# A change to a kernel

A Trainium2 kernel in Tile. Each change is traced through the code before it is run; then its result is given, and at the end why.

## The inputs

From the reference program:

~~~python
D_MODEL = 1024
BATCH = 1
SEQ = 512
DEPTH = 2
DA_HEADS = 4
DA_QK_DIM = 64
DA_V_DIM = 2 * DA_QK_DIM
DA_ROT_DIM = DA_QK_DIM // 4
ROPE_THETA = 500000.0
Q_BLOCK = 128
RET_HEADS = 4
RET_QK_DIM = 32
RET_V_DIM = 2 * RET_QK_DIM
RET_THETA = 10000.0
RET_CHUNK = 128
POOL_GROUPS = 4
POOL_DIM = 64
POOL_WINDOWS = (2, 4, 8, 16)
DA_WIDTH = DA_HEADS * DA_V_DIM
RET_WIDTH = RET_HEADS * RET_V_DIM
POOL_WIDTH = POOL_GROUPS * POOL_DIM
MIX_WIDTH = DA_WIDTH + RET_WIDTH + POOL_WIDTH
SPLIT_SIZES = (DA_HEADS * 2 * DA_QK_DIM, DA_HEADS * 2 * DA_QK_DIM, DA_WIDTH,
               RET_HEADS * RET_QK_DIM, RET_HEADS * RET_QK_DIM, RET_WIDTH, RET_WIDTH,
               POOL_WIDTH)
IN_WIDTH = 2560
D_FF = 2816
CONV_WIDTH = 3
EPS = 1e-6
HEAD_DIM = 64
N_HEADS_TOTAL = D_MODEL // HEAD_DIM
N_SB_HEADS = N_HEADS_TOTAL // 4
DIL_GROUPS = ((128, 1), (512, 4), (2048, 16))
N_DIL_GROUPS = len(DIL_GROUPS)
HEADS_PER_GROUP = (N_HEADS_TOTAL - N_SB_HEADS) // N_DIL_GROUPS
def setup_inputs(seed=0):
    out = dict(first_inputs(seed))
    for name, value in second_inputs(seed + 1).items():
        if name != "x":
            out[name + "_2"] = value
    return out
def setup_inputs(seed=0):
    import zlib
    import numpy as np
    out = dict(_drawn_inputs(seed))
    spreads = {}
    factors = {'norm_ffn1_2': 4.159, 'norm_mix_2': 3.731, 'norm_ffn2_2': 4.237}
    for name, (base, spread) in spreads.items():
        noise = np.random.default_rng([zlib.crc32(name.encode()), seed]).standard_normal(out[name].shape)
        drawn = base * np.exp(spread * noise) if base else spread * noise
        out[name] = __import__('jax').numpy.asarray(drawn.astype(out[name].dtype))
    for name, factor in factors.items():
        out[name] = (out[name] * factor).astype(out[name].dtype)
    return out
~~~

## The kernel

This version passes the check below. Parts that the changes do not touch are left out, as marked.

~~~python
import math
from contextlib import ExitStack
import ml_dtypes
import numpy as np
import concourse.bass as bass
import concourse.tile as tile
from concourse import mybir
from concourse._compat import with_exitstack
F32 = mybir.dt.float32
F32R = mybir.dt.float32r
BF = mybir.dt.bfloat16
AF = mybir.ActivationFunctionType
OP = mybir.AluOpType
AX = mybir.AxisListType.X
L = 2
D = 1024
T = 512
NT = T // 128
KD = D // 128
# ... lines 20 to 23 left out
CHUNK = 1024
# ... lines 25 to 28 left out
class Stream:
# ... lines 30 to 32 left out
        self.specs, self.raw, self.parts = [], {}, {}
# ... lines 34 to 38 left out
            t = self.raw_pool.tile([128, CHUNK], F32, name="wraw")
# ... lines 40 to 42 left out
    def split_ahead(self):
        while self.split < len(self.specs) and self.split - self.oldest < self.n_split:
            self.load_ahead()
            t = self.raw.pop(self.split)
            hi = self.split_pool.tile([128, CHUNK], F32R, name="whi")
            lo = self.split_pool.tile([128, CHUNK], F32R, name="wlo")
# ... lines 49 to 53 left out
    def take(self):
# ... lines 55 to 57 left out
        return i, self.parts[i]
    def release(self, i):
        self.done.add(i)
        del self.parts[i]
        while self.oldest in self.done:
# ... lines 63 to 65 left out
class Block:
    def __init__(self, tc, ctx, a, out):
        self.tc, self.nc, self.a, self.out = tc, tc.nc, a, out
        pool = lambda name, bufs=1, **kw: ctx.enter_context(tc.tile_pool(name=name, bufs=bufs, **kw))
        self.const = pool("const")
        self.keep = pool("keep")
        self.small = pool("small", 4)
        self.gains = pool("gains", 2)
        self.sq = pool("sq", 1)
        raw, parts = pool("wraw", 3), pool("wparts", 4)
        self.psum = pool("psum", 4, space=bass.MemoryType.PSUM)
        ctx.enter_context(tc.manual_schedule())
        self.st = Stream(self.nc, raw, parts, 3, 4)
        self.bg, self.credit = [], 0.0
        self.pending, self.clock = [], 0.0
        self.dense_tag = "a"
        self.n_half = 4
    def tick(self, ns):
        self.clock += ns
        while self.pending and self.pending[0][0] <= self.clock:
            self.pending.pop(0)[2]()
        self.credit += ns
        while self.bg and self.credit > 0:
            try:
                self.credit -= next(self.bg[0])
            except StopIteration:
# ... lines 92 to 97 stand in the diff
                pass
        self.credit = 0.0
    def bank(self, tag, name):
        return self.psum.tile([128, 512], F32, name=name, tag=tag)
    def flip(self):
        self.dense_tag = "b" if self.dense_tag == "a" else "a"
    def split_to(self, hi, lo, src, copy_from=None):
        self.nc.scalar.activation(hi, src, AF.Copy)
        self.nc.vector.tensor_sub(lo, src, hi.bitcast(F32))
    def rstd(self, out, ss, n):
        w = ss.shape[-1]
        self.nc.gpsimd.tensor_scalar(out, ss, 1.0 / n, EPS, op0=OP.mult, op1=OP.add)
        self.nc.gpsimd.tensor_tensor(out, out, self.mhalf[:, :w], op=OP.pow)
    def load_gain(self, src):
        g = self.gains.tile([128, D], F32, name="gain")
        self.nc.sync.dma_start(g, bass.AP(tensor=src.tensor, offset=src.offset, ap=[[0, 128], [1, D]]))
        return g
    def mm3a(self, ps, w, h, first, last):
        mm = self.nc.tensor.matmul
        mm(ps, w[0], h[0], start=first, stop=False)
        mm(ps, w[0], h[1], start=False, stop=False)
        mm(ps, w[1], h[0], start=False, stop=last)
    def mm3b(self, ps, h, w, first, last):
        mm = self.nc.tensor.matmul
        mm(ps, h[0], w[0], start=first, stop=False)
        mm(ps, h[0], w[1], start=False, stop=False)
        mm(ps, h[1], w[0], start=False, stop=last)
    def square_sum(self, acc, src, scale=1.0):
        s = self.sq.tile([128, 512], BF, name="sqs")
        self.nc.scalar.activation(s, src, AF.Square, scale=scale, accum_out=acc)
    def x_ready(self, t, n, ss):
        self.square_sum(ss[:, n:n + 1], self.X[:, t, n * 512:(n + 1) * 512])
    def new_h(self):
        self.H = (self.keep.tile([128, KD, T], F32R, name="h_hi"), self.keep.tile([128, KD, T], F32R, name="h_lo"))
    def x_rstd(self, ss):
        r = self.small.tile([128, 2], F32, name="rs")
# ... lines 134 to 136 left out
    def scaled_rows(self, t, r, gain):
        parts = []
        for n in range(2):
            xn = self.small.tile([128, 512], F32, name="xn", bufs=4)
# ... lines 141 to 144 left out
    def to_h(self, t, parts, tag):
        nc = self.nc
        for n in range(2):
            p = self.psum.tile([128, 4, 128], F32, name="ph", tag=tag)
            for j in range(4):
                nc.tensor.transpose(p[:, j, :], parts[n][:, j * 128:(j + 1) * 128], self.ident)
            hi = self.H[0][:, 4 * n:4 * n + 4, t * 128:(t + 1) * 128]
            lo = self.H[1][:, 4 * n:4 * n + 4, t * 128:(t + 1) * 128]
# ... lines 153 to 162 left out
    def fm(self, evacs, halves=False):
        tag = self.dense_tag
        blocks = []
        n = self.n_half if halves else 0
        if halves and n < len(evacs):
            self.fm(evacs[:n], True)
            return self.fm(evacs[n:])
        groups = [evacs] if halves else [[e] for e in evacs]
        for group in groups:
            got = []
            for e in group:
                if not halves:
                    got.append((self.st.take(), self.bank(tag, "pa"), e))
            if halves:
                for h in range(2):
                    self.flush(2 * h + 1)
                    for j, e in enumerate(group):
                        if h == 0:
                            got.append((self.st.take(), self.bank(tag, "pa"), e))
                        (i, w), ps, _ = got[j]
                        c = slice(h * 256, (h + 1) * 256)
                        self.fm_block(ps, w, c, 256)
                        if h == 1:
                            self.st.release(i)
                            got[j][2](ps)
            else:
                for (i, w), ps, e in got:
                    self.fm_block(ps, w, slice(0, 512), 512)
                    self.st.release(i)
                    e(ps)
# ... lines 193 to 197 left out
    def tm(self, nk, width, rows, evac, tag, tail=0):
        per = CHUNK // width
        n_chunks = nk // per
        head = max(0, n_chunks - tail)
        ps = [self.psum.tile([128, width], F32, name="pb", tag=tag) for _ in range(NT)]
        def one(w, k, t):
            j = k % per
            wk = [x[:, j * width:(j + 1) * width] for x in w]
            self.mm3b(ps[t], rows(k, t), wk, k == 0, k == nk - 1)
            self.tick(MM3 * width / 512)
        for c in range(head):
            i, w = self.st.take()
            for k in range(c * per, (c + 1) * per):
                for t in range(NT):
                    one(w, k, t)
            self.st.release(i)
        if head == n_chunks:
            for t in range(NT):
                evac(t, ps[t])
            return
        got = [self.st.take() for _ in range(head, n_chunks)]
        for t in range(NT):
            for c, (i, w) in enumerate(got):
                for k in range((head + c) * per, (head + c + 1) * per):
                    one(w, k, t)
                if t == NT - 1 and c < 1:
                    self.st.release(i)
            evac(t, ps[t])
        for i, w in got[1:]:
            self.st.release(i)
    def finish(self, nk, rows, gain, scale=None, post=None, final=False):
# ... lines 229 to 231 left out
        first, last = self.dense_tag, ("b" if self.dense_tag == "a" else "a")
        ss = [self.small.tile([128, 2], F32, name=f"ss{t}", tag="ss", bufs=8) for t in range(NT)]
        if post is not None:
            y0 = [None] * NT
            ys = [self.small.tile([128, 4], F32, name=f"ys{t}", tag="ss", bufs=8) for t in range(NT)]
        def part0(t, ps):
            if post is None:
                x = self.X[:, t, :512]
                nc.vector.scalar_tensor_tensor(x, ps, scale, x, op0=OP.mult, op1=OP.add)
# ... lines 241 to 244 left out
        def part1(t, ps):
            if post is None:
                x = self.X[:, t, 512:]
                nc.vector.scalar_tensor_tensor(x, ps, scale, x, op0=OP.mult, op1=OP.add)
# ... lines 249 to 253 left out
            def add():
                for n, src in ((0, y0[t]), (1, ps)):
                    x = self.X[:, t, n * 512:(n + 1) * 512]
                    nc.vector.scalar_tensor_tensor(src, src, ys[t][:, 3:4], post[:, n * 512:(n + 1) * 512],
                                                   op0=OP.mult, op1=OP.mult)
                    nc.vector.tensor_add(x, x, src)
                    if n == 0:
                        self.x_ready(t, 0, ss[t])
                normed(t)
            self.later(1600, t, add)
        def normed(t):
            self.x_ready(t, 1, ss[t])
            r = self.x_rstd(ss[t])
            def rows_of_h():
                parts = self.scaled_rows(t, r, gain)
                if final:
                    for n in range(2):
                        nc.sync.dma_start(self.out[0, t * 128:(t + 1) * 128, n * 512:(n + 1) * 512], parts[n])
# ... lines 272 to 278 stand in the diff
        self.dense_tag = last
        self.n_half = 4
        if final:
            self.flush(NT)
    def begin(self, gain):
        nc = self.nc
        self.new_h()
        for t in range(NT):
            nc.sync.dma_start(self.X[:, t], self.a["x"][0, t * 128:(t + 1) * 128])
        rows = {}
        def chain(t):
            ss = self.small.tile([128, 2], F32, name="ss", tag="ss", bufs=8)
            for n in range(2):
                self.x_ready(t, n, ss)
            rows[t] = self.scaled_rows(t, self.x_rstd(ss), gain)
        def turn(t):
            self.to_h(t, rows.pop(t), "b")
# ... lines 296 to 301 left out
    def mlp(self, conv, next_gain, final, post=None):
        nc = self.nc
        hid = (self.phase.tile([128, KF, T], F32R, name="hid_hi"), self.phase.tile([128, KF, T], F32R, name="hid_lo"))
        acts = {}
        def put(f, h):
            nc.scalar.activation(hid[0][:, f], h, AF.Copy)
            nc.vector.tensor_sub(hid[1][:, f], h, hid[0][:, f].bitcast(F32))
        def swiglu(i, ps):
            f, up = divmod(i, 2)
            if not up:
                g = self.phase.tile([128, 512], F32, name="act", bufs=3)
                nc.scalar.activation(g, ps, AF.Silu)
                acts[f] = g
            else:
                g = acts.pop(f)
                nc.vector.tensor_mul(g, g, ps)
                put(f, g)
        def conv_gelu(i, ps):
            f, val = divmod(i, 2)
            cw, cb = conv
            c = self.phase.tile([128, 512], F32, name="cv", tag="act", bufs=3)
            nc.scalar.activation(c, ps, AF.Identity, bias=cb[:, i:i + 1], scale=cw[:, 2, i:i + 1])
            for j, s in ((1, 1), (0, 2)):
                nc.vector.scalar_tensor_tensor(c[:, s:], ps[:, :T - s], cw[:, j, i:i + 1], c[:, s:],
                                               op0=OP.mult, op1=OP.add)
# ... lines 327 to 329 left out
            else:
                g = acts.pop(f)
# ... lines 332 to 334 left out
        self.fm(e[:4], halves=True)
        self.fm(e[4:])
        self.flip()
        rows = lambda k, t: [x[:, k, t * 128:(t + 1) * 128] for x in hid]
        self.finish(KF, rows, next_gain, scale=0.5, post=post, final=final)
    def mlp1(self, l, next_gain, final):
        nc, a = self.nc, self.a
        cw = self.phase.tile([128, 3, 2 * KF], F32, name="cw")
        cb = self.phase.tile([128, 2 * KF], F32, name="cb")
        nc.sync.dma_start(cw, a["conv_w"][l])
        nc.sync.dma_start(cb, a["conv_b"][l])
        post = a["norm_mlp_post"][l]
        self.mlp((cw, cb), next_gain, final, post)
    def ffn(self, l, next_gain, final):
# ... lines 349 to 354 stand in the diff
        nc.vector.stream_shuffle(sh, ps, mask)
        nc.vector.tensor_mul(out, ps, cos)
        nc.gpsimd.tensor_mul(sh, sh, sin)
        nc.gpsimd.tensor_add(out, out, sh)
    ROPE16 = [i ^ 8 if i < 16 else i for i in range(32)]
    ROPE32 = [i ^ 16 for i in range(32)]
    def fm_parts(self, tag, bufs):
        return [self.phase.tile([128, T], F32R, name=f"{tag}_{s}", tag=tag, bufs=bufs) for s in ("hi", "lo")]
    def load_masks(self):
# ... lines 364 to 443 stand in the diff
        units = [(h, t) for h in range(4) for t in range(NT)]
        e, at, rec, o = {}, {}, {}, {}
        def scores(h, t):
            n = 128 * (t + 1)
            q, k = fm[f"q{h}"], fm[f"k{h}"]
            if t == 0:
                rec[h] = self.small.tile([128, NT, 2], F32, name="rec", bufs=3)
            st = self.small.tile([128, 8], F32, name="st")
            es = []
            for m in range(2):
                p = slice(64 * m, 64 * m + 64)
                ps = self.bank(self.bg_tag, "psc")
                d = ps[:, n - 128:n]
                nc.tensor.matmul(d, self.ident_bf, self.causal_qk, start=True, stop=False, skip_group_check=True)
                nc.tensor.matmul(ps[:, :n], q[p, n - 128:n], k[p, :n], start=False, stop=True, skip_group_check=True)
                nc.vector.reduce_max(st[:, m:m + 1], ps[:, :n], axis=AX, negate=True)
                es.append((ps, self.scratch("e")))
            nc.vector.tensor_scalar(st[:, 2:4], st[:, 0:2], 0.125, None, op0=OP.mult)
            for m in range(2):
                ps, x = es[m]
                nc.scalar.activation(x[:, :n], ps[:, :n], AF.Exp, bias=st[:, 2 + m:3 + m], scale=0.125,
                                     accum_out=st[:, 4 + m:5 + m])
            r = rec[h][:, t]
            nc.vector.reciprocal(r, st[:, 4:6])
            nc.vector.scalar_tensor_tensor(st[:, 6:7], r[:, 1:2], st[:, 4:5], neglam, op0=OP.mult, op1=OP.mult)
            x0, x1 = es[0][1], es[1][1]
            nc.vector.scalar_tensor_tensor(x0[:, :n], x1[:, :n], st[:, 6:7], x0[:, :n], op0=OP.mult, op1=OP.add)
            e[h, t] = x0
        def turn(h, t):
            n = 128 * (t + 1)
            x = e.pop((h, t))
            ps = self.bank(self.bg_tag, "pat")
            for b in range(t + 1):
                nc.tensor.transpose(ps[:, b * 128:(b + 1) * 128], x[:, b * 128:(b + 1) * 128], self.ident)
            y = self.scratch("at")
            nc.scalar.activation(y[:, :n], ps[:, :n], AF.Copy)
            at[h, t] = y
        def values(h, t):
            y = at.pop((h, t))
            if t == 0:
                o[h] = self.psum.tile([128, NT, 128], F32, name="po", tag=self.bg_tag)
            for b in range(t + 1):
# ... lines 486 to 494 stand in the diff
            self.rstd(ms[:, 1], ms[:, 0], 128)
            nc.gpsimd.tensor_mul(x, x, ms[:, 1, :, None].to_broadcast([128, NT, 128]))
            return x
        def store(h, x):
# ... lines 499 to 504 stand in the diff
            if i < len(units):
                scores(*units[i])
                yield 1500
            if 1 <= i <= len(units):
                turn(*units[i - 1])
                yield 1500
            if 2 <= i <= len(units) + 1:
                h, t = units[i - 2]
                values(h, t)
                if t == NT - 1:
                    normed[h] = norm(h)
                yield 1500
            if i >= 4:
                h, t = units[i - 4]
                if t == NT - 1:
                    store(h, normed.pop(h))
                    yield 1000
    def split_scaled(self, dst, ps, col):
# ... lines 523 to 561 stand in the diff
            x = self.scratch("rc").rearrange("p (g d) -> p g d", g=8)
            nc.vector.tensor_add(x, ps, st[:, 1, :, None].to_broadcast([128, 8, 64]))
            s = self.scratch("rsq").rearrange("p (g d) -> p g d", g=8)
# ... lines 565 to 586 stand in the diff
                g = 2 * c + s
# ... lines 588 to 618 stand in the diff
        self.neg_tri, self.neg_ones = tri[:, 0], tri[:, 1]
        rope = ph.tile([128, 2, T], F32, name="rope")
        load(rope, a["c_rope16"])
        nc.scalar.preload_act_table_set("natural_log_exp_and_others")
        v = ph.tile([128, NT, 6, 3, 64], F32, name="v")
        nc.gpsimd.memset(v[:, :, :, 1], 1.0)
        v_sb = ph.tile([128, NT, 256], F32, name="v_sb")
        fm = {}
        new_fm = lambda name: ph.tile([128, T], F32, name="fm" + name, tag="fm", bufs=17)
        def dil(name):
            def evac(ps):
                fm[name] = new_fm(name)
                self.rope(fm[name], ps, self.ROPE16, rope[:, 0], rope[:, 1])
            return evac
        def plain(name, scale):
            def evac(ps):
                fm[name] = new_fm(name)
                nc.scalar.activation(fm[name], ps, AF.Copy, scale=scale)
            return evac
        def v_rows(g):
            def rows(k, t):
                return [self.tokens(x[:, k], g, t) for x in self.H]
            return rows
        def to_v(g):
            def evac(t, ps):
                nc.scalar.activation(v[:, t, 2 * g:2 * g + 2, 0::2], ps.rearrange("p (a b d) -> p a b d", a=2, b=2), AF.Copy)
            return evac
        def to_vsb(t, ps):
            nc.scalar.activation(v_sb[:, t], ps, AF.Copy)
        o_dil = (ph.tile([128, 2, T], F32R, name="od_hi"), ph.tile([128, 2, T], F32R, name="od_lo"))
        o_sb = (ph.tile([128, 2, T], F32R, name="os_hi"), ph.tile([128, 2, T], F32R, name="os_lo"))
        tag = self.dense_tag
        self.fm([dil("q0"), dil("q2"), dil("q4"), dil("k0")], halves=True)
        self.fm([dil("k2"), dil("k4")])
# ... lines 653 to 655 left out
        self.fm([dil(n) for n in ("q1", "q3", "q5", "k1", "k3", "k5")])
# ... lines 657 to 661 left out
        self.drain()
# ... lines 663 to 683 left out
        rows = lambda k, t: [x[:, t * 128:(t + 1) * 128] for x in y[k]]
        self.finish(KD, rows, next_gain, scale=1.0, final=final)
# ... lines 686 to 688 left out
    def dilated(self, half, fm, v, o_dil):
        nc = self.nc
        done = {}
        for s in range(2):
# ... lines 693 to 697 left out
            mm = lambda out, lhsT, rhs, first: nc.tensor.matmul(out, lhsT, rhs, start=first, stop=True,
                                                                skip_group_check=True)
            rows = [q[0][:, n * 128:(n + 1) * 128] for n in range(4)]
# ... lines 701 to 750 left out
                    ps = self.psum.tile([128, 4, 128], F32, name="pst", tag=self.bg_tag)
# ... lines 752 to 760 left out
            first = True
            queue = []
            for i in range(len(tiles) + 1):
# ... lines 764 to 766 left out
                if i >= 1:
                    for x, t, g, cols in queue.pop(0):
# ... lines 769 to 771 left out
                        first = False
# ... lines 773 to 777 left out
            lo, hi = slice(0, 64), slice(64, 128)
# ... lines 779 to 785 left out
    def stick(self, fm, v, o_sb):
        nc = self.nc
        mm = lambda out, lhsT, rhs, first: nc.tensor.matmul(out, lhsT, rhs, start=first, stop=True,
                                                            skip_group_check=True)
        for h in range(4):
# ... lines 791 to 807 left out
            yield 7000
            for b in range(NT):
                mm(z[b], self.neg_tri, sp[b], False)
                for b2 in range(b + 1, NT):
                    mm(z[b][:, (b2 - b) * 128:], self.neg_ones, sp[b2], False)
            w = []
            for b in range(NT):
                n = T - 128 * b
                x = self.scratch("sw")
                nc.scalar.activation(x[:, :n], z[b], AF.Exp)
                w.append(x[:, :n])
            yield 5000
            if s == 0:
                po = self.bank(self.bg_tag, "pos")
            for b in range(NT):
                mm(po[p, b * 128:], v[:, b, h * 64:(h + 1) * 64], w[b], b == 0)
            if s == 1:
                self.split_to(o_sb[0][:, c], o_sb[1][:, c], po)
            yield 1000
GAIN = {"mix1": "norm_mix_pre", "mlp1": "norm_mlp_pre", "ffn1": "norm_ffn1_2", "mix2": "norm_mix_2", "ffn2": "norm_ffn2_2"}
@with_exitstack
def body(ctx, tc, a, out, stages):
    nc = tc.nc
    B = Block(tc, ctx, a, out)
    for kind, l in stages:
        B.st.specs += [a["w_" + kind][l, i] for i in range(N_CHUNKS[kind])]
    B.ident = B.const.tile([128, 128], F32, name="ident")
    nc.sync.dma_start(B.ident, a["c_ident"])
    B.mhalf = B.const.tile([128, 8], F32, name="mhalf")
    nc.vector.memset(B.mhalf, -0.5)
    B.X = B.const.tile([128, NT, D], F32, name="X")
    gains = [a[GAIN[kind]][l] for kind, l in stages] + [a["norm_final_2"]]
    B.begin(B.load_gain(gains[0]))
    for i, (kind, l) in enumerate(stages):
        with tc.tile_pool(name=f"ph{i}", bufs=1) as B.phase:
# ... lines 843 to 849 stand in the diff
    c["c_ident"] = np.eye(128, dtype=np.float32)
    q, k = i[:, None], i[None, :]
    masked = lambda ok: np.where(ok, 0.0, NEG)
    causal = masked(k <= q)
    resid = masked((k <= q) & (k % 4 == q % 4))
# ... lines 855 to 861 stand in the diff
        half = rot // 2
        inv = np.float32(theta) ** (-np.arange(0, rot, 2, dtype=np.float32) / np.float32(rot))
        ang = (np.arange(T, dtype=np.float32)[None, :] * inv.astype(np.float32)[:, None]).astype(np.float32)
        cos, sin = np.cos(ang.astype(np.float64)), np.sin(ang.astype(np.float64))
        tab = np.zeros((128, 2, T))
        tab[:, 0] = 1.0
        for p in range(128):
            d = p % head
            if d < rot:
                tab[p, 0] = cos[d % half]
# ... lines 872 to 893 stand in the diff
    return w.reshape(L, KD, 128, n, 128).transpose(0, 3, 2, 1, 4).reshape(L, n, 128, CHUNK)
def tiles_b(w, width):
    per = CHUNK // width
    k, n = w.shape[1] // (128 * per), w.shape[2] // width
    return w.reshape(L, k, per, 128, n, width).transpose(0, 4, 1, 3, 2, 5).reshape(L, n * k, 128, CHUNK)
def arrange(inp):
    a = {}
    for name in ("x", "norm_mix_pre", "norm_mix_post", "lambda_q1", "lambda_k1", "lambda_q2", "lambda_k2",
# ... lines 902 to 915 stand in the diff
    a["w_mlp1"] = np.concatenate([pairs(up[:, :, :FF], up[:, :, FF:]), tiles_b(inp["w_down"], 512)], axis=1)
    for n in ("1", "2"):
        a["w_ffn" + n] = np.concatenate([pairs(inp[f"ffn{n}_w_gate_2"], inp[f"ffn{n}_w_up_2"]),
                                         tiles_b(inp[f"ffn{n}_w_down_2"], 512)], axis=1)
    w = inp["w_in_2"]
    fa, order = tiles_a(w), []
    take = lambda n: order.append(fa[:, n:n + 1])
    for n in (0, 2, 4, 6, 8, 10):
        take(n)
    order += [tiles_b(w[:, :, 1536 + 256 * g:1792 + 256 * g], 256) for g in range(3)]
    for n in (1, 3, 5, 7, 9, 11, 18, 19, 20, 21):
        take(n)
    order.append(tiles_b(w[:, :, 2816:3072], 256))
    for n in range(24, 40):
        take(n)
    both = np.stack([inp["w_proj_dil_2"], inp["w_proj_sb_2"]], axis=1).reshape(L, 2, 2, 128, 4, 2, 128)
    order.append(both.transpose(0, 4, 3, 5, 1, 2, 6).reshape(L, 4, 128, CHUNK))
    a["w_mix2"] = np.concatenate(order + [tiles_b(inp["w_out_2"], 512)], axis=1)
    cw = inp["conv_w"].reshape(L, 3, 2, KF, 128).transpose(0, 4, 1, 3, 2)
    a["conv_w"] = np.ascontiguousarray(cw).reshape(L, 128, 3, 2 * KF)
    cb = inp["conv_b"].reshape(L, 2, KF, 128).transpose(0, 3, 2, 1)
    a["conv_b"] = np.ascontiguousarray(cb).reshape(L, 128, 2 * KF)
    cols = np.zeros((L, 128, 8), np.float32)
    cols[:, :, 0] = inp["diff_subln"]
# ... lines 940 to 946 stand in the diff
    import concourse.bacc as bacc
    from concourse.bass_utils import run_bass_kernel_spmd
    arrays = arrange({k: np.asarray(v) for k, v in inputs.items()})
    nc = bacc.Bacc("TRN2", target_bir_lowering=False, num_devices=1)
    a = {name: nc.dram_tensor(name, x.shape, mybir.dt.from_np(x.dtype), kind="ExternalInput").ap()
         for name, x in arrays.items()}
    out = nc.dram_tensor("out", (1, T, D), F32, kind="ExternalOutput").ap()
    with tile.TileContext(nc) as tc:
# ... lines 955 to 957 left out
~~~

## The check

Each version is built for the chip and then run in the instruction-level simulator with its race detector on. The run must end, and the outputs must be finite and agree with the reference within bounds. A version can fail by a data race, a semaphore race, a deadlock, NaN or inf, wrong values, a read of memory that it has not written, or a refusal by the build. The simulator fills memory that was never written with NaN and refuses most reads of bytes that still belong to an earlier tile. Tile gives a tile its slot at its first write; tiles of one tag take their slots in the order in which the code first writes them, while other ready work may be reordered; a deadlock over slots is found when the kernel is built.

## Change 1, to the kernel above

~~~diff
--- before.py
+++ after.py
@@ -92,6 +92,12 @@
                 self.bg.pop(0)
         if not self.bg:
             self.credit = min(self.credit, 0.0)
+    def until(self, ready):
+        while not ready():
+            try:
+                next(self.bg[0])
+            except StopIteration:
+                self.bg.pop(0)
     def drain(self):
         while self.bg:
             for _ in self.bg.pop(0):
@@ -272,7 +278,7 @@
                 else:
                     self.later(1800 if t < NT - 1 else math.inf, t, lambda: self.to_h(t, parts, first))
             self.later(2300 if post is None else 4300, t, rows_of_h)
-        self.tm(nk, 512, rows, part0, first, tail=2)
+        self.tm(nk, 512, rows, part0, first)
         if not final:
             self.new_h()
         self.tm(nk, 512, rows, part1, last, tail=3 if post is None else 4)
@@ -349,6 +355,8 @@
         self.mlp(None, next_gain, final)
     def scratch(self, name):
         return self.phase.tile([128, 512], F32, name=name, tag="scr", bufs=self.n_scr)
+    def spare(self, name):
+        return self.small.tile([128, 512], F32, name=name, tag="xn", bufs=4)
     def rope(self, out, ps, mask, cos, sin):
         nc = self.nc
         sh = self.scratch("sh")
@@ -364,80 +372,81 @@
         self.bg_tag = "b" if self.dense_tag == "a" else "a"
         w = sum(n for _, n in BF_CONSTS)
         t = self.phase.tile([128, w], BF, name="masks")
-        self.nc.sync.dma_start(t, self.a["c_bf"])
+        self.nc.gpsimd.dma_start(t, self.a["c_bf"])
         at = 0
         for name, width in BF_CONSTS:
             setattr(self, name, t[:, at:at + width])
             at += width
     def mix1(self, l, next_gain, final):
         nc, a, ph = self.nc, self.a, self.phase
-        self.n_scr = 10
+        self.n_scr = 8
         lam_init = 0.8 - 0.6 * math.exp(-0.3 * l)
-        load = nc.sync.dma_start
+        load = nc.gpsimd.dma_start
+        rope_q, rope_k = [[self.scratch(f"rope_{s}{j}") for j in range(2)] for s in "qk"]
+        for src, tabs in (("c_rope_rq", rope_q), ("c_rope_rk", rope_k)):
+            for j in range(2):
+                load(tabs[j], a[src][:, j])
+        rope_da = ph.tile([128, 2, T], F32, name="rope_da")
+        load(rope_da, a["c_rope16"])
+        rope_da = rope_da[:, 0], rope_da[:, 1]
         self.load_masks()
-        rope_da = ph.tile([128, 2, T], F32, name="rope_da", tag="rope")
-        load(rope_da, a["c_rope16"])
-        lams = ph.tile([128, 4, 64], F32, name="lams")
+        lams = self.spare("lams")[:, :256].rearrange("p (a d) -> p a d", a=4)
         for j, name in enumerate(("lambda_q1", "lambda_k1", "lambda_q2", "lambda_k2")):
             s = a[name][l]
             load(lams[:, j], bass.AP(tensor=s.tensor, offset=s.offset, ap=[[0, 128], [1, 64]]))
         cols = ph.tile([128, 8], F32, name="cols")
         load(cols, a["mix_cols"][l])
-        pw = ph.tile([128, 2, 64], F32, name="pw")
-        load(pw, a["pool_w"][l])
-        band = ph.tile([128, 2, 4, 128], F32, name="band")
+        pw = ph.tile([128, 2, 128], F32, name="pw")
+        nc.gpsimd.memset(pw, 0.0)
+        for s in range(2):
+            p = slice(64 * s, 64 * s + 64)
+            load(pw[p, :, p], a["pool_w"][l, p])
+        band = ph.tile([128, 4, 128], F32, name="band")
         load(band, a["c_band"])
-        bprev = ph.tile([128, 4, 16], F32, name="bprev")
-        load(bprev, a["c_bprev"])
-        decay = ph.tile([128, 4, T], F32, name="decay")
-        load(decay, a["c_decay"])
+        bedge = ph.tile([128, 2, 4, 16], F32, name="bedge")
+        load(bedge, a["c_bedge"])
         post = a["norm_mix_post"][l]
         lam = ph.tile([128, 8], F32, name="lam")
-        nc.vector.tensor_mul(lams[:, 0], lams[:, 0], lams[:, 1])
-        nc.vector.tensor_mul(lams[:, 2], lams[:, 2], lams[:, 3])
-        nc.vector.reduce_sum(lam[:, 0:1], lams[:, 0], axis=AX)
-        nc.vector.reduce_sum(lam[:, 1:2], lams[:, 2], axis=AX)
-        nc.scalar.activation(lam[:, 2:4], lam[:, 0:2], AF.Exp)
-        nc.vector.tensor_sub(lam[:, 4:5], lam[:, 3:4], lam[:, 2:3])
-        nc.vector.tensor_scalar(lam[:, 5:6], lam[:, 4:5], -lam_init, None, op0=OP.add)
         neglam = lam[:, 5:6]
-        nc.vector.tensor_scalar(cols[:, 0:1], cols[:, 0:1], 1.0 - lam_init, None, op0=OP.mult)
+        def lambdas():
+            nc.vector.tensor_mul(lams[:, 0], lams[:, 0], lams[:, 1])
+            nc.vector.tensor_mul(lams[:, 2], lams[:, 2], lams[:, 3])
+            nc.vector.reduce_sum(lam[:, 0:1], lams[:, 0], axis=AX)
+            nc.vector.reduce_sum(lam[:, 1:2], lams[:, 2], axis=AX)
+            nc.scalar.activation(lam[:, 2:4], lam[:, 0:2], AF.Exp)
+            nc.vector.tensor_sub(lam[:, 4:5], lam[:, 3:4], lam[:, 2:3])
+            nc.vector.tensor_scalar(lam[:, 5:6], lam[:, 4:5], -lam_init, None, op0=OP.add)
+            nc.vector.tensor_scalar(cols[:, 0:1], cols[:, 0:1], 1.0 - lam_init, None, op0=OP.mult)
         fm = {}
-        mix_da = [self.fm_parts("mda", 8) for _ in range(4)]
-        v_da = ph.tile([128, NT, 512], F32, name="v_da", tag="v_da")
+        mix = {}
+        v_da = ph.tile([128, NT, 512], F32, name="v_da")
         vg = ph.tile([128, NT, 512], F32, name="vg")
         u = ph.tile([128, NT, 256], F32, name="u")
         def to_fm(name, mask, tab):
             def evac(ps):
-                fm[name] = ph.tile([128, T], F32, name="fm" + name, tag="fm", bufs=10)
-                self.rope(fm[name], ps, mask, tab()[:, 0], tab()[:, 1])
+                fm[name] = ph.tile([128, T], F32, name="fm" + name, tag="fm", bufs=7)
+                self.rope(fm[name], ps, mask, *tab)
             return evac
         def to_tm(dst):
             def evac(t, ps):
                 nc.scalar.activation(dst[:, t], ps, AF.Copy)
             return evac
         h_rows = lambda k, t: [x[:, k, t * 128:(t + 1) * 128] for x in self.H]
-        da = lambda n: to_fm(n, self.ROPE16, lambda: rope_da)
-        self.fm([da("q0"), da("k0"), da("q1"), da("k1")], halves=True)
-        self.tm(KD, 512, h_rows, to_tm(v_da), self.dense_tag)
-        fm_order = (("q2", "k2"), ("q3", "k3"))
-        self.bg.append(self.diff_attention(fm, v_da, neglam, cols[:, 0:1], mix_da))
-        for q, k in fm_order:
-            self.fm([da(q), da(k)])
-        rope_r = ph.tile([128, 2, T], F32, name="rope_r", tag="rope")
-        load(rope_r, a["c_rope32"])
-        ret = lambda n: to_fm(n, self.ROPE32, lambda: rope_r)
-        self.fm([ret("qr"), ret("kr")])
-        self.tm(KD, 512, h_rows, to_tm(vg), self.dense_tag)
-        self.tm(KD, 256, h_rows, to_tm(u), self.dense_tag)
-        self.drain()
-        mix_rp = [self.fm_parts("fm", 10) for _ in range(4)]
-        self.bg.append(self.retention(fm, vg, decay, cols[:, 2:4], mix_rp))
-        self.bg.append(self.pooling(u, band, bprev, pw, cols[:, 4:6], mix_rp))
-        self.drain()
+        da = lambda n: to_fm(n, self.ROPE16, rope_da)
+        dense = self.dense_tag
+        self.fm([to_fm("qr", self.ROPE32, rope_q), to_fm("kr", self.ROPE32, rope_k), da("q0"), da("k0")], halves=True)
+        self.tm(KD, 512, h_rows, to_tm(vg), dense)
+        self.bg.append(self.retention(fm, vg, cols[:, 2:4], mix))
+        self.tm(KD, 256, h_rows, to_tm(u), dense)
+        lambdas()
+        self.bg.append(self.pooling(u, band, bedge, pw, cols[:, 4:6], mix))
+        self.tm(KD, 512, h_rows, to_tm(v_da), dense)
+        self.bg.append(self.diff_attention(fm, v_da, neglam, cols[:, 0:1], mix))
+        self.fm([da(n + str(h)) for h in (1, 2, 3) for n in "qk"])
         def rows(k, t):
-            c = slice(t * 128, (t + 1) * 128)
-            return [x[:, c] for x in (mix_da[k] if k < 4 else mix_rp[k - 4])]
+            k = (k + 4) % KD
+            self.until(lambda: k in mix)
+            return [x[:, t * 128:(t + 1) * 128] for x in mix[k]]
         self.finish(KD, rows, next_gain, post=post, final=final)
     def diff_attention(self, fm, v, neglam, gcol, mix):
         nc = self.nc
@@ -486,9 +495,9 @@
                 nc.tensor.matmul(o[h][:, t], y[:, b * 128:(b + 1) * 128], v[:, b, h * 128:(h + 1) * 128],
                                  start=b == 0, stop=b == t)
         def norm(h):
-            x = self.scratch("on").rearrange("p (t d) -> p t d", t=NT)
+            x = self.spare("on").rearrange("p (t d) -> p t d", t=NT)
             nc.vector.tensor_mul(x, o.pop(h), rec[h][:, :, 0:1].to_broadcast([128, NT, 128]))
-            s = self.scratch("osq").rearrange("p (t d) -> p t d", t=NT)
+            s = self.spare("osq").rearrange("p (t d) -> p t d", t=NT)
             nc.gpsimd.tensor_mul(s, x, x)
             ms = self.small.tile([128, 2, NT], F32, name="oms")
             nc.vector.reduce_sum(ms[:, 0], s, axis=AX)
@@ -499,6 +508,7 @@
             ps = self.bank(self.bg_tag, "pot")
             for t in range(NT):
                 nc.tensor.transpose(ps[:, t * 128:(t + 1) * 128], x[:, t], self.ident)
+            mix[h] = self.fm_parts("mix", 16)
             self.split_scaled(mix[h], ps, gcol)
         normed = {}
         for i in range(len(units) + 4):
@@ -523,39 +533,50 @@
         nc = self.nc
         nc.scalar.activation(dst[0], ps, AF.Identity, bias=0.0, scale=col)
         nc.vector.scalar_tensor_tensor(dst[1], ps, col, dst[0].bitcast(F32), op0=OP.mult, op1=OP.subtract)
-    def retention(self, fm, vg, decay, gcols, mix):
-        nc = self.nc
+    def retention(self, fm, vg, gcols, mix):
+        nc = self.nc
+        mm = nc.tensor.matmul
+        q, k = fm["qr"], fm["kr"]
         sg = vg[:, :, 256:]
         nc.scalar.activation(sg, sg, AF.Silu)
-        o = [self.psum.tile([128, 2, 4, 64], F32, name=f"pr{j}", tag=self.bg_tag) for j in range(2)]
-        q, k = fm["qr"], fm["kr"]
-        units = [(h, b) for h in range(4) for b in range(NT)]
-        sd, opened = {}, set()
-        def scores(h, b):
+        kt = self.scratch("kt")
+        ps = self.bank(self.bg_tag, "pkt")
+        for b in range(NT):
+            nc.tensor.transpose(ps[:, b * 128:(b + 1) * 128], k[:, b * 128:(b + 1) * 128], self.ident)
+        nc.scalar.activation(kt, ps, AF.Copy)
+        yield 1500
+        sd = []
+        for h in range(4):
             p = slice(32 * h, 32 * h + 32)
-            n = T - 128 * b
-            ps = self.bank(self.bg_tag, "prs")
-            nc.tensor.matmul(ps[:, :n], k[p, b * 128:(b + 1) * 128], q[p, b * 128:], start=True, stop=True)
-            x = self.scratch("sd")
-            nc.vector.tensor_mul(x[:, :n], ps[:, :n], decay[:, h, :n])
-            sd[h, b] = x
-        def values(h, b):
-            x = sd.pop((h, b))
-            for t in range(b, NT):
-                j = t // 2
-                nc.tensor.matmul(o[j][:, t % 2, h], x[:, (t - b) * 128:(t - b + 1) * 128],
-                                 vg[:, b, h * 64:(h + 1) * 64], start=j not in opened, stop=b == t,
-                                 skip_group_check=True)
-                opened.add(j)
-        for i in range(len(units) + 1):
-            if i < len(units):
-                scores(*units[i])
-            if i >= 1:
-                values(*units[i - 1])
-            yield 1000
+            ps = self.psum.tile([128, NT, 128], F32, name="prs", tag=self.bg_tag)
+            for b in range(NT):
+                c = slice(b * 128, (b + 1) * 128)
+                mm(ps[:, b], k[p, c], q[p, c], start=True, stop=True)
+            x = self.spare("sd").rearrange("p (b t) -> p b t", b=NT)
+            nc.vector.tensor_mul(x, ps, self.keep_kq[:, None, :].to_broadcast([128, NT, 128]))
+            sd.append(x)
+            yield 1500
+        state = self.phase.tile([128, 2, 4, 64], F32, name="state")
+        nc.gpsimd.memset(state, 0.0)
+        pst = self.psum.tile([128, 4, 64], F32, name="pst", tag=self.bg_tag)
         xs = []
         for j in range(2):
-            ps = o[j].rearrange("p t h d -> p (t h) d")
+            o = self.psum.tile([128, 2, 4, 64], F32, name="pr", tag=self.bg_tag)
+            for t in (2 * j, 2 * j + 1):
+                for h in range(4):
+                    mm(o[:, t % 2, h], sd[h][:, t], vg[:, t, h * 64:(h + 1) * 64],
+                       start=t % 2 == 0 and h == 0, stop=t == 0, skip_group_check=True)
+                if t > 0:
+                    mm(o[:, t % 2], q[:, t * 128:(t + 1) * 128], state[:, t % 2], start=False, stop=True,
+                       skip_group_check=True)
+                if t < NT - 1:
+                    mm(pst, kt[:, t * 128:(t + 1) * 128], vg[:, t, :256], start=t == 0, stop=True,
+                       skip_group_check=True)
+                    for h in range(4):
+                        p = slice(32 * h, 32 * h + 32)
+                        nc.vector.tensor_copy(state[p, (t + 1) % 2, h], pst[p, h])
+                yield 2500
+            ps = o.rearrange("p t h d -> p (t h) d")
             st = self.small.tile([128, 4, 8], F32, name="rst", bufs=2)
             nc.vector.reduce_sum(st[:, 0], ps, axis=AX, negate=True)
             nc.vector.tensor_scalar(st[:, 1], st[:, 0], 1.0 / 64, None, op0=OP.mult)
@@ -565,22 +586,25 @@
             nc.gpsimd.tensor_mul(s, x, x)
             nc.vector.reduce_sum(st[:, 2], s, axis=AX)
             self.rstd(st[:, 3], st[:, 2], 64)
-            y = self.scratch("rn")
-            nc.gpsimd.tensor_mul(y.rearrange("p (t c) -> p t c", t=2), x.rearrange("p (t h) d -> p t (h d)", t=2),
+            nc.gpsimd.tensor_mul(s.rearrange("p (t h) d -> p t (h d)", t=2), x.rearrange("p (t h) d -> p t (h d)", t=2),
                                  sg[:, 2 * j:2 * j + 2])
-            y = y.rearrange("p (g d) -> p g d", g=8)
-            nc.vector.tensor_mul(y, y, st[:, 3, :, None].to_broadcast([128, 8, 64]))
+            y = self.scratch("rn").rearrange("p (g d) -> p g d", g=8)
+            nc.gpsimd.tensor_mul(y, s, st[:, 3, :, None].to_broadcast([128, 8, 64]))
             xs.append(y)
-            yield 1000
+            yield 2500
+        yield 5000
         for c in range(2):
             ps = self.bank(self.bg_tag, "prt")
             for t in range(NT):
                 src = xs[t // 2][:, 4 * (t % 2) + 2 * c:4 * (t % 2) + 2 * c + 2]
                 nc.tensor.transpose(ps[:, t * 128:(t + 1) * 128], src.rearrange("p h d -> p (h d)"), self.ident)
-            self.split_scaled(mix[c], ps, gcols[:, c:c + 1])
+            parts = self.fm_parts("mix", 16)
+            self.split_scaled(parts, ps, gcols[:, c:c + 1])
+            mix[4 + c] = parts
             yield 1000
-    def pooling(self, u, band, bprev, pw, gcols, mix):
-        nc = self.nc
+    def pooling(self, u, band, bedge, pw, gcols, mix):
+        nc = self.nc
+        pooled = []
         for c in range(2):
             ps = self.bank(self.bg_tag, "ppl")
             for s in range(2):
@@ -588,31 +612,27 @@
                 p = slice(64 * s, 64 * s + 64)
                 for b in range(NT):
                     src = u[:, b, g * 64:(g + 1) * 64]
-                    nc.tensor.matmul(ps[p, b * 128:(b + 1) * 128], src, band[:, int(b > 0), g],
+                    nc.tensor.matmul(ps[p, b * 128:(b + 1) * 128], src, band[:, g],
                                      start=b == 0, stop=True, skip_group_check=True)
-                for b in range(NT - 1):
-                    src = u[:, b, g * 64:(g + 1) * 64]
-                    nc.tensor.matmul(ps[p, (b + 1) * 128:(b + 1) * 128 + 16], src, bprev[:, g],
+                for b in range(NT):
+                    src = u[:, max(b - 1, 0), g * 64:(g + 1) * 64]
+                    nc.tensor.matmul(ps[p, b * 128:b * 128 + 16], src, bedge[:, int(b > 0), g],
                                      start=False, stop=True, skip_group_check=True)
+                yield 2000
             x = self.scratch("pl")
             nc.scalar.activation(x, ps, AF.Copy)
-            yield 1500
-            py = self.bank(self.bg_tag, "ppy")
-            py2 = self.bank(self.bg_tag, "ppy")
-            for s, q in ((0, py), (1, py2)):
-                p = slice(64 * s, 64 * s + 64)
-                nc.tensor.matmul(q[p], pw[p, c], x[p], start=True, stop=True)
-            for s, q in ((0, py), (1, py2)):
-                p = slice(64 * s, 64 * s + 64)
-                hi, lo = [x[p] for x in mix[2 + c]]
-                nc.scalar.activation(hi, q[p], AF.Identity, bias=0.0, scale=gcols[p, c:c + 1])
-                nc.vector.scalar_tensor_tensor(lo, q[p], gcols[p, c:c + 1], hi.bitcast(F32),
-                                               op0=OP.mult, op1=OP.subtract)
-            yield 1500
+            pooled.append(x)
+        for c in range(2):
+            ps = self.bank(self.bg_tag, "ppy")
+            nc.tensor.matmul(ps, pw[:, c], pooled[c], start=True, stop=True)
+            parts = self.fm_parts("mix", 16)
+            self.split_scaled(parts, ps, gcols[:, c:c + 1])
+            mix[6 + c] = parts
+            yield 2000
     def mix2(self, l, next_gain, final):
         nc, a, ph = self.nc, self.a, self.phase
         self.n_scr = 8
-        load = nc.sync.dma_start
+        load = nc.gpsimd.dma_start
         self.load_masks()
         tri = ph.tile([128, 2, 128], F32, name="tri")
         load(tri, a["c_tri"])
@@ -843,7 +863,7 @@
             f = B.ffn if kind in ("ffn1", "ffn2") else getattr(B, kind)
             f(l, gains[i + 1], i == len(stages) - 1)
 BF_CONSTS = [("ident_bf", 128), ("causal_qk", 128), ("resid_qk", 128), ("window_qk", 256),
-             ("causal_kq", 128), ("resid_kq", 128), ("window_kq", 256), ("strict_kq", 128)]
+             ("causal_kq", 128), ("resid_kq", 128), ("window_kq", 256), ("strict_kq", 128), ("keep_kq", 128)]
 def constants():
     c = {}
     i = np.arange(128)
@@ -855,7 +875,8 @@
     window = np.concatenate([masked(k >= q), causal], axis=1)
     window_t = np.concatenate([causal.T, masked(k >= q).T], axis=1)
     strict_t = masked(k < q).T
-    c["c_bf"] = np.concatenate([np.eye(128), causal, resid, window, causal.T, resid.T, window_t, strict_t],
+    c["c_bf"] = np.concatenate([np.eye(128), causal, resid, window, causal.T, resid.T, window_t, strict_t,
+                                 (k <= q).T],
                                axis=1).astype(ml_dtypes.bfloat16)
     c["c_tri"] = np.stack([-(q >= k).astype(np.float32), -np.ones((128, 128), np.float32)], axis=1)
     def rope(head, rot, theta):
@@ -872,22 +893,21 @@
                 tab[p, 1] = -sin[d % half] if d < half else sin[d % half]
         return tab.astype(np.float32)
     c["c_rope16"] = rope(64, 16, 500000.0)
-    c["c_rope32"] = rope(32, 32, 10000.0)
-    log_g = np.log(1.0 - 2.0 ** (-5.0 - np.arange(4)))
-    diff = np.arange(T)[None, :] - i[:, None]
-    dec = np.where(diff >= 0, np.exp(np.maximum(diff, 0) * log_g[:, None, None]), 0.0) * 32 ** -0.5
-    c["c_decay"] = np.ascontiguousarray(dec.transpose(1, 0, 2)).astype(np.float32)
-    band = np.zeros((128, 2, 4, 128))
-    prev = np.zeros((128, 4, 16))
+    r = rope(32, 32, 10000.0).astype(np.float64)
+    gamma = (1.0 - 2.0 ** (-5.0 - np.arange(4)))[i // 32, None, None]
+    t = np.arange(T)[None, None, :]
+    c["c_rope_rq"] = (r * gamma ** t).astype(np.float32)
+    c["c_rope_rk"] = (r * gamma ** -t.astype(np.float64) * 32 ** -0.5).astype(np.float32)
+    band = np.zeros((128, 4, 128))
+    edge = np.zeros((128, 2, 4, 16))
     for g, w in enumerate((2, 4, 8, 16)):
-        for first in range(2):
-            for t in range(128):
-                n = min(t + 1, w) if first == 0 else w
-                band[max(0, t - w + 1):t + 1, first, g, t] = 1.0 / n
-                band[t, first, g, t] -= 1.0
+        for t in range(128):
+            band[max(0, t - w + 1):t + 1, g, t] = 1.0 / w
+            band[t, g, t] -= 1.0
         for t in range(w - 1):
-            prev[128 + t - w + 1:, g, t] = 1.0 / w
-    c["c_band"], c["c_bprev"] = band.astype(np.float32), prev.astype(np.float32)
+            edge[:t + 1, 0, g, t] = 1.0 / (t + 1) - 1.0 / w
+            edge[128 + t - w + 1:, 1, g, t] = 1.0 / w
+    c["c_band"], c["c_bedge"] = band.astype(np.float32), edge.astype(np.float32)
     return c
 def tiles_a(w):
     n = w.shape[2] // 128
@@ -902,14 +922,12 @@
                  "norm_mlp_pre", "norm_mlp_post", "norm_ffn1_2", "norm_mix_2", "norm_ffn2_2", "norm_final_2"):
         a[name] = np.ascontiguousarray(inp[name])
     w = inp["w_in"]
-    fa, order = tiles_a(w), []
-    for h in (0, 1):
+    fa = tiles_a(w)
+    order = [fa[:, 12:14], fa[:, 0:1], fa[:, 4:5], tiles_b(w[:, :, 1792:2304], 512), tiles_b(w[:, :, 2304:], 256),
+             tiles_b(w[:, :, 1024:1536], 512)]
+    for h in (1, 2, 3):
         order += [fa[:, h:h + 1], fa[:, 4 + h:5 + h]]
-    order.append(tiles_b(w[:, :, 1024:1536], 512))
-    for h in (2, 3):
-        order += [fa[:, h:h + 1], fa[:, 4 + h:5 + h]]
-    order += [fa[:, 12:14], tiles_b(w[:, :, 1792:2304], 512), tiles_b(w[:, :, 2304:], 256)]
-    a["w_mix1"] = np.concatenate(order + [tiles_b(inp["w_out"], 512)], axis=1)
+    a["w_mix1"] = np.concatenate(order + [tiles_b(np.roll(inp["w_out"], -512, axis=1), 512)], axis=1)
     def pairs(g, u):
         return np.stack([tiles_a(g), tiles_a(u)], axis=2).reshape(L, 2 * KF, 128, CHUNK)
     up = inp["w_up"]
@@ -940,7 +958,8 @@
     cols[:, :, 2:4] = inp["ret_norm"].reshape(L, 2, 128).transpose(0, 2, 1)
     cols[:, :, 4:6] = inp["pool_scale"].reshape(L, 2, 128).transpose(0, 2, 1)
     a["mix_cols"] = cols
-    a["pool_w"] = np.ascontiguousarray(inp["pool_w"].reshape(L, 2, 2, 64, 64).transpose(0, 2, 3, 1, 4)).reshape(L, 128, 2, 64)
+    pw = inp["pool_w"].reshape(L, 2, 2, 64, 64).transpose(0, 2, 3, 1, 4)
+    a["pool_w"] = np.ascontiguousarray(pw).reshape(L, 128, 2, 64)
     a.update(constants())
     return a
 def kernel(**inputs):
~~~

### Trace

1. The hunks in order.
- `until` steps `self.bg[0]` until a condition holds.
- `finish` drops `tail=2` from its first `tm`.
- `spare` takes [128,512] F32 tiles from `small`, tag "xn", bufs=4.
- `load_masks` and the mix loads move to `nc.gpsimd.dma_start`.
- `mix1`: `n_scr` 10 to 8, "fm" 10 to 7, four rope tables in "scr", `lams` in "xn", `pw` zero-padded, `band`/`bedge` reshaped, `lambdas()` deferred, dense order changed, `mix` a dict with tag "mix" bufs=16.
- `diff_attention`: `on`, `osq` in "xn"; `mix[h]` made at the store.
- `retention`: chunked with a state; four `sd` tiles in "xn"; banks `pkt`, `prs`, `pst`, `pr`, `prt`.
- `pooling`: edge matmuls, block-diagonal `pw`.
- Host: `keep_kq`, decayed ropes, band and edge, weight order, rolled `w_out`.

2. Does the weight order match the takes? Dense takes are qr, kr, q0, k0 (`fa[:,12:14]`, `fa[:,0:1]`, `fa[:,4:5]`), vg 1792:2304, u 2304:, v 1024:1536, then q/k of heads 1, 2, 3. The host list gives that order. `np.roll(w_out, -512)` puts old rows 512.. first, and `k = (k + 4) % KD` maps 0 to `mix[4]` and 4 to `mix[0]`. They agree.

3. Can `until` run dry? `bg` holds retention (mix 4, 5), pooling (6, 7), attention (0..3). The dense loop asks 4, 5, 6, 7, 0, 1, 2, 3. Each `StopIteration` pops one generator and the next supplies the key. With no tail the first `tm` visits k=7 (`mix[3]`) last, so every bank of the background tag has its last write before the second `tm` takes that tag.

4. Retention algebra: q carries gamma^t, k carries gamma^-s * 32^-0.5, so the product is the old decay. `keep_kq` is `(k <= q).T`, the causal mask in key-by-query layout. gamma^-511 for head 0 is (31/32)^-511, about 1e7, finite in fp32. At t=0, h=0 `start` clears the bank of `o`; the other heads find clear bits and overwrite; for t=1 the same, then `state[:, 1]` adds. At t=2 a new `o` starts, and t=3 adds `state[:, 1]` again, rewritten after t=2. `state` is zeroed off its diagonal blocks, and the copies write only partitions 32h with column h. `pst` starts once at t=0 and is read between groups; the Trainium skill's PSUM page allows a synchronised read in mid-accumulation. Values hold.

5. Pooling: `band` 1/w, the edge at b=0 adds 1/(t+1)-1/w on rows 0..t, and b>0 uses the previous block. `start=b == 0` per half touches different quadrants (p 0-63, 64-127), which the same skill page makes independent. `pw[p, :, p]` is written after the memset of `pw`, an overlap that Tile orders. Legal: gpsimd touches only SBUF here.

6. Space: scr 20 to 16 KiB, fm 20 to 14, mda 16 to mix 32, decay 8 removed, band 4 to 2, state +2, bedge and pw under +1, lams -1. The sum shrinks slightly, so no space refusal follows.

7. Tag "xn", bufs=4. Who holds a slot, and until when? `lams = self.spare("lams")` is first written by the four lambda DMAs at the top of `mix1`. Its last readers are in `lambdas()`, `nc.vector.reduce_sum(lam[:, 1:2], lams[:, 2], axis=AX)`, called after `self.tm(KD, 256, h_rows, to_tm(u), dense)`. So `lams` occupies one of four slots through that whole `tm`.

8. Retention is appended before that `tm`. Its scores loop writes `x = self.spare("sd")` for h=0..3 and keeps them: `sd.append(x)`. Their readers are `mm(o[:, t % 2, h], sd[h][:, t], ...)` for t=0..3, all emitted after the fourth `sd`. None can be released before the fourth is written. Live tiles: lams + 4 = 5 in 4 slots.

9. Is the fourth `sd` emitted before `lambdas()`? The `tm` of width 256 ticks KD*NT = 32 times by `MM3 * 256 / 512`, so it earns 16*MM3. Starting from credit at most 0 (about 0, no background left), the steps kt, sd0, sd1, sd2 cost 1500 each, so sd3 is emitted once 6000 is exceeded: MM3 > 375. MM3's line is left out. Three 512-column matmuls at the warm rate in the skill's TensorE page (about 216 ns each) make about 650, giving 10400. Then kt at tick 1, sd3 near tick 19, and even the first state step precede `lambdas()`.

10. Could a small MM3 save it? Tag "fm" has 7 slots: qr, kr, q0, k0, q1, k1, q2. k2 and q3 need kr and qr freed; k3 needs q0 or k0, last read by `scores(0, 3)`. That lies after retention (1500+6000+15000+5000+2000 = 29500), pooling 12000 and 9000 of attention: 50500. The earnings before k3's evacuation are 16+32+48 = 96 MM3, if `fm_block` (not printed) ticks one MM3 per k. Below MM3 of about 526 that tag would stall instead. At 650 it earns 62400 and is fine. So no value of MM3 clears both.

11. What does sd3 then wait for? `nc.vector.tensor_mul(x, ps, self.keep_kq...)` is on VectorE and its slot comes from lams, or from sd0..2. The release of lams needs the VectorE instructions in `lambdas()`, later on the same queue; that of sd0 needs matmuls reading sd3's group, later too. `ctx.enter_context(tc.manual_schedule())` indicates that emission order is retained, so VectorE waits on itself. Only if the scheduler moved `lambdas()` ahead of sd3 would the slot come free; the lambdas are independent and ready, so that is the one doubt.

12. Other slots: "scr" of 8 holds four ropes until qr and kr are evacuated, plus `sh`; later kt, `rc`, `rsq`, two `rn`, `sh` make 6. "mix" 16 = 8 pairs, exact. `on` and `osq` use two "xn" at a time. These fit.

13. Weighing: values, banks, space and weight order hold. The first fault is the five-tile demand on four "xn" slots in retention, with lams read only after sd3 in VectorE order. It should show as a slot deadlock found at build. The remaining doubt is whether ready work is reordered under manual scheduling.

Verdict before the run: it deadlocks (chance of passing: 22 in 100).

### Result

The version deadlocked.

~~~text
DeadlockException: Deadlock detected!
Tile wraw_218 (needed by I-219, InstDMACopy from kernel.py::40) is waiting for a slot of tag 'wraw' (without tag= or offset=, a tile's tag is its name) of pool 'wraw' (bufs=3); all of that tag's slots are held by wraw_208, wraw_210, wraw_212.
Tile xn_206 (needed by I-207, InstTensorScalarPtr from kernel.py::147) is waiting for a slot of tag 'xn' (without tag= or offset=, a tile's tag is its name) of pool 'small' (bufs=4); all of that tag's slots are held by lams_135, xn_177, xn_179, xn_204.
If the tiles on a line above must be live at the same time, raise bufs= for their tag or give some of them another tag.
  line 973, in kernel: with tile.TileContext(nc) as tc:
~~~

## Trying a fix

The "xn" line is the root. `xn_206`, needed by I-207 at kernel.py::147, belongs to `scaled_rows`, so the stall comes in the input rows, before the `sd` demand of steps 7 and 8. Its four slots are held by `lams_135`, `xn_177`, `xn_179` and `xn_204`. Two row tiles' pairs make four; the change's `lams = self.spare("lams")` makes five in bufs=4. The pairs wait for transposes, likely emitted after I-207, and `lams` waits for `lambdas()`, behind the dense work. `wraw_218`, with bufs=3, likely follows from it. A repair can keep `lams` out of the tag, which also leaves four slots for the four `sd` tiles. A phase tile of its own serves both places.

~~~diff
--- before.py
+++ after.py
@@ -391,5 +391,5 @@
         rope_da = rope_da[:, 0], rope_da[:, 1]
         self.load_masks()
-        lams = self.spare("lams")[:, :256].rearrange("p (a d) -> p a d", a=4)
+        lams = ph.tile([128, 4, 64], F32, name="lams")
         for j, name in enumerate(("lambda_q1", "lambda_k1", "lambda_q2", "lambda_k2")):
             s = a[name][l]
~~~

With `lams` outside "xn", the two pairs of rows fit, and later the four `sd` tiles do. The phase pool gains 1024 bytes: about 97344 per partition against 98368 before the change, so space should hold. The risk is "fm" with 7 slots: `k3` needs `scores(0, 3)` emitted, 50500 of credit against 96 ticks of the left-out `MM3`, about 62400 at 650. A hidden numeric fault in the decayed ropes is less likely. Chance of passing: 77 in 100.

The patched version passed the check.

The pass confirms that giving `lams` its own tile in `ph` removes the stall and that no second fault stopped this check; the patched version was not run on a chip. It cures the fault and adds no order. It gives up only the change's saving of the separate `lams` tile, 1024 bytes per partition. The try's order of transposes after I-207 was a guess at left-out lines, marked as likely. Its two space totals are each 256 bytes low: the phase tiles printed for `mix1` sum to 97600 bytes per partition with the patch and 98624 before the change, so the difference between them stands.

## Why change 1 failed

The rule that decides the case is that tiles which must be live together each need a slot of their tag, and a tile keeps its slot until its last access, here a read. Its first half comes from the build's own message.

Before the change `lams` was a `ph` tile, so it took no slot from the rows of `scaled_rows`, however long it lived. Deferring that arithmetic is harmless while the tile stays outside the shared tag.

On a chip. The build stops while the instructions are being ordered, so no program exists and nothing reaches a chip.

The trace in hindsight. Step 7 decided it: `lams` keeps one of four `xn` slots until `lambdas()`.

Step 13 is false: "The first fault is the five-tile demand on four "xn" slots in retention". None of the tiles in the message is named `sd`. The fifth tile comes from `scaled_rows`, a user of the tag that steps 7 and 8 never list.

The `sd` clash of steps 8, 9 and 11 was not reached, since the build stopped earlier. The patched version lacks it, because four `sd` then have four slots. Step 10's possible stall on tag `fm` remains in the patched version's code and did not occur there. Steps 9 and 10 rest on the unprinted `MM3`, and step 10 also on `fm_block`.

To carry over. When a long-lived tile is moved into a shared tag, list every user of that tag, including deferred work queued earlier and flushed later, and count the tiles live together before the moved tile's last read.
